# A change to a kernel

A Trainium2 kernel in raw Bass. Each change is traced through the code before it is run; then its result is given, and at the end why.

## The inputs

From the reference program:

~~~python
D_MODEL = 1024
BATCH = 1
SEQ = 512
DEPTH = 1
CHUNK = 64
GMLP_BLOCK = 128
GMLP_WIDTH = D_MODEL
GMLP_GROUPS = 8
GMLP_GROUP_DIM = GMLP_WIDTH // GMLP_GROUPS
MLSTM_HEADS = 4
MLSTM_HEAD_DIM = 256
MLSTM_WIDTH = MLSTM_HEADS * MLSTM_HEAD_DIM
CONV_K = 4
FFN_DIM = 4 * D_MODEL
EPS = 1e-6
OFF_U = 0
OFF_V = OFF_U + GMLP_WIDTH
OFF_Q = OFF_V + GMLP_WIDTH
OFF_K = OFF_Q + MLSTM_WIDTH
OFF_MV = OFF_K + MLSTM_WIDTH
OFF_O = OFF_MV + MLSTM_WIDTH
OFF_I = OFF_O + MLSTM_WIDTH
OFF_F = OFF_I + MLSTM_HEADS
OFF_GA = OFF_F + MLSTM_HEADS
OFF_GB = OFF_GA + D_MODEL
IN_COLS = OFF_GB + D_MODEL
_first_inputs = first_inputs
_narrow_inputs = first_inputs
DEPTH_2 = 2
HEAD_DIM = 64
A_HEADS = 4
DILATED_PATTERNS = ((128, 1), (512, 4), (2048, 16))
WIN_BLOCK = 64
B_HEADS = 8
MLA_Q_LORA = 384
MLA_KV_LORA = 256
MLA_NOPE = 64
MLA_ROPE = 32
MLA_V = 64
ROPE_THETA = 10000.0
C_HEADS = 4
DIFF_QK = 32
DIFF_V = 64
D_FF = 2816
QUERY_BLOCK = 128
NEG_INF = -1e30
def setup_inputs(seed=0):
    out = dict(first_inputs(seed))
    for name, value in second_inputs(seed + 1).items():
        if name != "x":
            out[name + "_2"] = value
    return out
def setup_inputs(seed=0):
    import zlib
    import numpy as np
    out = dict(_drawn_inputs(seed))
    spreads = {}
    factors = {'conv_b': 6.487,
     'ffn1_norm_2': 8.0,
     'mix_norm_2': 8.0,
     'mla_q_norm_2': 8.0,
     'mla_w_uq_2': 5.788,
     'mla_kv_norm_2': 8.0,
     'diff_lambda_q1_2': 8.0,
     'diff_lambda_k1_2': 8.0,
     'diff_lambda_q2_2': 8.0,
     'diff_lambda_k2_2': 8.0,
     'diff_head_norm_2': 41.789,
     'ffn2_norm_2': 8.0,
     'final_norm_2': 8.061}
    for name, (base, spread) in spreads.items():
        noise = np.random.default_rng([zlib.crc32(name.encode()), seed]).standard_normal(out[name].shape)
        drawn = base * np.exp(spread * noise) if base else spread * noise
        out[name] = __import__('jax').numpy.asarray(drawn.astype(out[name].dtype))
    for name, factor in factors.items():
        out[name] = (out[name] * factor).astype(out[name].dtype)
    return out
~~~

## The kernel

This version passes the check below. Parts that the changes do not touch are left out, as marked.

~~~python
import math
from contextlib import ExitStack
import numpy as np
import concourse.bass as bass
from concourse import mybir
F32 = mybir.dt.float32
I32 = mybir.dt.int32
ACT = mybir.ActivationFunctionType
ALU = mybir.AluOpType
AX_X = mybir.AxisListType.X
P = 128
S = 512
ST = S // P
D = 1024
DT = D // P
EPS = 1e-6
TWO_PI = 2.0 * math.pi
HEADS = 4
HEAD_DIM = 256
VT = HEAD_DIM // P
GROUPS = 8
CONV_K = 4
# ... lines 23 to 26 left out
NOPE, ROPE = 64, 32
Q_TILES, KV_TILES = 3, 2
SCALE_A = 64.0**-0.5
SCALE_B = (NOPE + ROPE) ** -0.5
# ... lines 31 to 41 left out
ORDER_1 = (each("ada0", 8) + each("v", 4) + each("u", 4) + each("ga", 4)
           + [x for c in range(8) for x in (("qk", c), ("ada1", c))]
           + each("mv", 2) + each("ada2", 1) + each("mv", 2, 2) + each("ada2", 1, 1)
           + [x for c in range(4) for x in (("o", c), ("ada2", 2 + c))]
# ... lines 46 to 52 stand in the diff
LAYER_CHUNKS = sum(n for _, n in CHUNKS_2)
LAYER_TILES = sum(n for _, n in TILES_2)
assert LAYER_CHUNKS % RING == 0 and LAYER_TILES % BANKS == 0
SHAPES = {"u": (8, 16, 8, 8), "ga": (8, 16, 8, 8), "qk": (8, 16, 16, 8), "o": (8, 16, 8, 8),
          "gb": (8, 16, 8, 8), "out1": (8, 16, 8, 8),
# ... lines 58 to 62 left out
FF_HALF = FF_TILES // 2
FF_QUADS = [list(range(4 * n, 4 * n + 4)) for n in range(FF_HALF // 4)]
DOWN_PAIRS = DT // 2
# ... lines 66 to 69 left out
    for layer in range(LAYERS):
# ... lines 71 to 73 left out
    for name, layer, n, groups in phases:
# ... lines 75 to 89 left out
    at, found = 0, {}
# ... lines 91 to 97 left out
    found, counts, at = {}, {}, 0
# ... lines 99 to 110 left out
COL1 = starts(COLS_1, [])
# ... lines 112 to 115 left out
N_COLS = N_COLS_1 + LAYERS * N_COLS_2
IDENT, SWAP, ONES, MEAN256, HEAD_ONES = range(5)
N_CONSTS = 5
# ... lines 119 to 153 left out
Q_IN, KV_IN, PE_IN, QC_IN, KC_IN, QA_IN, KA_IN = 0, 3, 5, 6, 8, 10, 12
def build(nc: bass.Bass, A: dict, out: bass.AP):
    with ExitStack() as ctx:
# ... lines 157 to 159 left out
        def sem(name):
            if name not in names:
                names[name] = ctx.enter_context(nc.semaphore(name))
            return names[name]
        h = sb("h", [P, DT, S])
        xn = sb("xn", [P, DT, S])
        ring = sb("ring", [P, RING, SLOT_UNITS * UNIT])
        cols = sb("cols", [P, N_COLS])
        rs = sb("rs", [P, S])
        consts = sb("consts_sb", [P, N_CONSTS, P])
        stat = sb("stat", [P, 64])
        mod = sb("mod", [P, 48])
        arena = sb("arena", [P, 33792])
        ps = ctx.enter_context(nc.psum_tensor("ps", [P, 8, S], F32))
        ident, swap, ones = consts[:, IDENT, :], consts[:, SWAP, :], consts[:, ONES, :]
        def part(at, tiles, width=S):
            return arena[:, at:at + tiles * width].rearrange("p (t s) -> p t s", t=tiles)
        merged = part(0, 8)
        qf = part(4096, 8)
        kf = part(8192, 8)
        mv = part(12288, 4, D)
        so = part(16384, 8)
# ... lines 182 to 189 stand in the diff
        bs_row = part(13312, GROUPS, P)
        mix_base = part(14336, GROUPS, P)
        hid1 = part(0, FF_TILES)
        rows = arena[0:4, 26624:26624 + 8 * S].rearrange("p (t s) -> p t s", t=8)
        wif = arena[:, 0:DT * 36].rearrange("p (k m) -> p k m", k=DT)
        gate_b = sb("gate_b", [4, 2])
        gain_a = stat[:, 48:56]
        r_col = stat[:, 56:60]
        cact = stat[:, 0:8]
        gain1 = stat[:, 8:16]
# ... lines 200 to 205 stand in the diff
        bn_mv = sb("bn_mv", [P, ST, 2])
        hid2 = part(0, F_TILES)
        hid_t = arena[:, 11264:19712].rearrange("p (j q s) -> p j q s", j=3, q=F_HALF)
        xn_t = arena[:, 19712:23808].rearrange("p (j q s) -> p j q s", j=4, q=4)
        rq = arena[:, 23808:24320]
        square_of = part(27392, 2)
        gate_w = arena[:, 26624:27392].rearrange("p (b s) -> p b s", b=3)
        up_w = sb("up_w", [P, 1, S])
        hid1_t = arena[:, 16384:25600].rearrange("p (j q s) -> p j q s", j=3, q=12)
        xn1_t = [arena[:, at:at + 4 * HALF].rearrange("p (q s) -> p q s", q=4) for at in (25600, 27392, 28416)]
        sums = arena[:, 29696:33792].rearrange("p (c w) -> p c w", c=2)
# ... lines 217 to 250 left out
        def wait(eng, name, value):
            if not (isinstance(value, int) and value <= 0):
                eng.wait_ge(sem(name), value)
        def wait_chunk(pe, name, c, it=0, per_it=0, layer=0):
            slot, before = chunk(name, c, it, per_it, layer)
            pe.wait_ge(sem(f"landed{slot}"), 16 * before + 16)
        def wait_bank(pe, name, t, it=0, per_it=0, layer=0):
            b, before = bank(name, t, it, per_it, layer)
            wait(pe, f"evacuated{b}", before)
        def wait_evacuated(eng, name, t, it=0, per_it=0, layer=0):
            b, before = bank(name, t, it, per_it, layer)
            eng.wait_ge(sem(f"evacuated{b}"), before + 1)
        def evacuated_count(name, t, layer=0):
            b, before = bank(name, t, 0, 0, layer)
            return sem(f"evacuated{b}"), before + 1
        def evacuated(name, t):
            return sem(f"evacuated{TILE_AT[name, t] % BANKS}")
        def bank_ap(name, t):
            return ps[:, TILE_AT[name, t] % BANKS, :]
# ... lines 270 to 273 left out
        def steps(eng, total, per_body, body, peel=0):
            full = total // per_body
            for it in range(full):
                body(it, range(per_body))
            if total % per_body:
                body(full, range(total % per_body))
        def wait_tile(eng, name, u, it=0, layer=0):
            K, upc, total, per = SHAPES[name]
            it, u = it + u // per, u % per
            unit = u * K + K - 1
            if (unit + 1) % upc == 0:
                slot, before = chunk(name, unit // upc, it, per * K // upc, layer)
                eng.wait_ge(sem(f"used{slot}"), before + 1)
            else:
# ... lines 288 to 299 stand in the diff
                        if k == 0:
                            wait_bank(pe, name, u, it, per, layer)
                        if ready is not None and u == 0:
                            pe.wait_ge(*ready(k))
                        slot = chunk(name, unit // upc, it, per_chunks, layer)[0]
                        w = ring[:, slot, (unit % upc) * UNIT:(unit % upc + 1) * UNIT]
                        mm = nc.tensor.matmul(bank_ap(name, u), w, moving(k), start=(k == 0), stop=(k == K - 1))
                        if (unit + 1) % upc == 0:
                            mm.then_inc(sem(f"used{slot}"), 1)
# ... lines 309 to 315 stand in the diff
                wait_chunk(pe, name, 2 * half + c, layer=layer)
            for st in range(ST):
                wait_bank(pe, name, tile_base + st, layer=layer)
                for k in range(DT):
                    slot = chunk(name, 2 * half + k // 4, 0, 0, layer)[0]
                    w = ring[:, slot, (k % 4) * S:(k % 4 + 1) * S]
                    mm = nc.tensor.matmul(bank_ap(name, tile_base + st), xn[:, k, st * P:(st + 1) * P], w,
                                          start=(k == 0), stop=(k == DT - 1))
                    if st == ST - 1 and k % 4 == 3:
                        mm.then_inc(sem(f"used{slot}"), 1)
                    elif k == DT - 1:
                        mm.then_inc(sem(f"{name}_tile"), 1)
        def wait_token_tile(eng, name, half, st, layer=0, halves=2):
# ... lines 329 to 331 left out
            else:
                eng.wait_ge(sem(f"{name}_tile"), 3 * half + st + 1 + layer * 3 * halves)
# ... lines 334 to 337 left out
        def act_square(act, q, slot_buf, src, scale=1.0):
            wait(act, "sq_added", q - 1)
            nc.scalar.activation(slot_buf, src, ACT.Square, scale=scale).then_inc(sem("sq_made"), 1)
# ... lines 341 to 348 left out
        def pe_norm_sums(pe, last_square):
            pe.wait_ge(sem("sq_added"), last_square)
            for st in range(ST):
                mm = nc.tensor.matmul(ps[:, 7, st:st + 1], ssq[:, st * P:(st + 1) * P], ones[:, 0:1],
                                      start=True, stop=True)
            mm.then_inc(sem("nrm_sum"), 1)
# ... lines 355 to 357 left out
        def dve_norm(dve, n, width):
# ... lines 359 to 363 left out
            for st in range(ST):
                last = nc.vector.tensor_scalar(ssq[:, st * P:(st + 1) * P], ident, nrm[:, 2, st:st + 1], None,
# ... lines 366 to 378 left out
        def _(sp):
            def load_one(name, src, units, total, layer):
                for c in range(total):
                    slot, before = chunk(name, c, 0, 0, layer)
                    wait(sp, f"used{slot}", before)
                    nc.sync.dma_start(ring[:, slot, 0:units * UNIT], src[layer * total + c, :, :])\
                        .then_inc(sem(f"landed{slot}"), 16)
            def load_down(name, src, layer):
                for c in range(3 * DOWN_PAIRS):
                    slot, before = chunk(name, c, 0, 0, layer)
                    cols_c = 4 * len(DOWN_QUADS[c % 3]) * UNIT
                    wait(sp, f"used{slot}", before)
                    nc.sync.dma_start(ring[:, slot, 0:cols_c], src[layer * 3 * DOWN_PAIRS + c, :, 0:cols_c])\
                        .then_inc(sem(f"landed{slot}"), 16)
            for name, c in ORDER_1:
                slot, before = chunk(name, c, 0, 0, 0)
                wait(sp, f"used{slot}", before)
# ... lines 396 to 411 left out
        def _(pool):
            nc.gpsimd.dma_start(cols[:, :], A["cols"]).then_inc(sem("in_cols"), 16)
            nc.gpsimd.dma_start(consts[:, :, :], A["consts"]).then_inc(sem("in_consts"), 16)
# ... lines 415 to 418 left out
            nc.gpsimd.dma_start(bs_row, A["bs_row"]).then_inc(sem("in_mix"), 16)
            nc.gpsimd.dma_start(lam_in[:, :, :, :], A["lam"]).then_inc(sem("in_lam"), 16)
            pool.wait_ge(sem("in_mix"), 32)
            nc.gpsimd.memset(ws_t[P // 2:P, :, 0:P // 2], 0.0).then_inc(sem("ws_masked"), 1)
# ... lines 423 to 429 stand in the diff
            def window(layer, n):
                if n > 2:
                    pool.wait_ge(sem("minima"), UNITS_2 * layer + 2 * (n - 3) + 2)
                nc.gpsimd.dma_start(bias_a(n), A["log_c"][n, :, :, :]).then_inc(sem(f"windows{n % 3}"), 16)
# ... lines 434 to 467 left out
        def _(pe):
            pe.wait_ge(sem("in_consts"), 16)
            pe_norm(pe, 0, 8)
            def ada_columns(g, tiles, bank):
                pe.wait_ge(sem("ada_summed"), g + 1)
                for n in tiles:
                    mm = nc.tensor.matmul(ps[:, bank, n:n + 1], ada_sum[g][:, n * P:(n + 1) * P], ones[:, 0:1],
                                          start=True, stop=True)
                mm.then_inc(sem("ada_columns"), 1)
# ... lines 477 to 479 left out
            for k in range(DT):
                pe.wait_ge(sem("xn1"), k + 1)
                if k == 0:
                    pe.wait_ge(sem("ada_made"), 2)
                mm = nc.tensor.matmul(ps[0:36, 5, :], wif[:, k, :], xn[:, k, :], start=(k == 0), stop=(k == DT - 1))
            mm.then_inc(sem("gates_made"), 1)
# ... lines 486 to 489 left out
            for half in range(2):
                wait(pe, "ws_base", 4 * half)
                nc.tensor.matmul(ps[:, 4, :], ones, ws_t[:, 4 * half:4 * half + 4, :], start=True, stop=True)\
                    .then_inc(sem("ws_sums"), 1)
            for g in range(GROUPS):
                wait_bank(pe, "mix", g)
                pe.wait_ge(sem("v_normed"), ST)
                for nb in range(ST):
                    mm = nc.tensor.matmul(bank_ap("mix", g)[:, nb * P:(nb + 1) * P], v_tok[:, nb, g * P:(g + 1) * P],
                                          ws_t[:, g, :], start=True, stop=True)
                mm.then_inc(sem("mix_tile"), 1)
            pe_product(pe, "ga", lambda k: xn[:, k, :])
            pe.wait_ge(sem("rows_ready"), 1)
            for st in range(ST):
                mm = nc.tensor.matmul(ps[:, 7, st * HEADS:(st + 1) * HEADS], rows[:, 2, st * P:(st + 1) * P],
                                      ident[0:HEADS, 0:HEADS], start=True, stop=True)
            mm.then_inc(sem("a_cols"), 1)
            for n in range(2 * HEADS):
                hd, which = n // 2, n % 2
                wait(pe, "spread_read", n - 1)
                pick = consts[0:HEADS, IDENT, hd:hd + 1].to_broadcast([HEADS, P])
                nc.tensor.matmul(ps[:, 4 + which, :], pick, rows[:, 4 + which, :], start=True, stop=True)\
                    .then_inc(sem("spread"), 1)
            pe_product(pe, "qk", lambda k: xn[:, k, :])
            for half in range(2):
# ... lines 515 to 523 stand in the diff
                    t = ST * hd + j
                    wait_bank(pe, "cell", t)
                    for v in range(VT):
                        mm = nc.tensor.matmul(bank_ap("cell", t)[:, 0:S - j * P],
# ... lines 528 to 564 stand in the diff
                number, chunk_number = SEVEN_AT[name, layer, pair], SEVEN_CHUNK_AT[name, layer, pair * len(groups)]
                bank0 = 4 * (number % 2)
                homes = {"a": (3, 0), "e": (0, 0), "b": (0, 1), "g": (1, 0), "d": (1, 1), "c": (2, 0), "f": (2, 1)}
                opened = set()
                wait(pe, "pair_taken", number - 1)
                read = ahead(bank0) if ahead is not None else {}
                for n, quads in enumerate(groups):
# ... lines 572 to 576 left out
                    places = [(product, i) for product in order for i in range(len(quads))]
                    if by_quads:
                        places = [(product, i) for i in range(len(quads)) for product in order]
                    for product, i in places:
                        at, half = homes[product]
# ... lines 582 to 591 left out
                        if ready is not None:
                            pe.wait_ge(*ready(product, quads[i]))
                        if at in read:
                            pe.wait_ge(*read.pop(at))
                        mm = nc.tensor.matmul(out_ap, w, operand(product, quads[i]), start=at not in opened,
                                              stop=last_chunk and i == len(quads) - 1, skip_group_check=True)
                        opened.add(at)
                        if last_chunk and product == "a" and i == len(quads) - 1:
                            mm.then_inc(sem("pair_a"), 1)
                        elif (product, i) == places[-1]:
                            mm.then_inc(sem(f"used{slot}"), 1)
# ... lines 603 to 622 left out
            def operand_ready(idx):
                def ready(product, quad):
# ... lines 625 to 632 left out
            def ff2_operand(product, q):
                late = q - 12
# ... lines 635 to 670 left out
            for layer in range(LAYERS):
# ... lines 672 to 701 left out
                for t in range(4):
                    wait_bank(pe, "uk", t, layer=layer)
                    for k in range(KV_TILES):
                        w = ring[:, slot, (t * KV_TILES + k) * UNIT:(t * KV_TILES + k + 1) * UNIT]
                        mm = nc.tensor.matmul(bank_ap("uk", t), w, proj[:, KV_IN + k, :], start=(k == 0),
                                              stop=(k == KV_TILES - 1))
                    mm.then_inc(sem("uk_tile"), 1)
                for t in range(ST):
                    wait_bank(pe, "uv", t, layer=layer)
                    for k in range(KV_TILES):
                        w = ring[:, slot, (8 + 4 * k) * UNIT:(12 + 4 * k) * UNIT]
                        mm = nc.tensor.matmul(bank_ap("uv", t), proj[:, KV_IN + k, t * P:(t + 1) * P], w,
                                              start=(k == 0), stop=(k == KV_TILES - 1))
                    mm.then_inc(sem("uv_tile" if t < ST - 1 else f"used{slot}"), 1)
                def scores(n):
# ... lines 717 to 730 left out
                    for u in range(2):
# ... lines 732 to 739 left out
                        mm = nc.tensor.matmul(ps[:, 2 * (n % 2) + u, :], q, k, start=True, stop=True)
                    mm.then_inc(sem("scores"), 1)
                def turn(n):
                    kind, _, i = step(n)
                    for u in ((i % 2,) if kind == "C" else (0, 1)):
# ... lines 745 to 750 left out
                        for kt in range(ST):
                            mm = nc.tensor.transpose(ps[:, 4 + u, kt * P:(kt + 1) * P],
                                                     prob(unit)[:, kt * P:(kt + 1) * P], ident)
                        mm.then_inc(sem(f"turned{4 + u}"), 1)
                def weigh(j):
# ... lines 756 to 759 left out
                    for kt in range(ST):
                        for u in range(2):
# ... lines 762 to 767 left out
                            mm = nc.tensor.matmul(ps[64 * u:64 * u + 64, 6 + j % 2, :], v, probs_t[2 * (j % 2) + u][:, kt, :],
# ... lines 769 to 772 left out
                    for i in range(ST):
                        for u in range(2):
                            mm = nc.tensor.matmul(ps[64 * u:64 * u + 64, 4, i * P:(i + 1) * P],
                                                  inv_p[:, j % 2, u, i:i + 1].to_broadcast([P, 64]), ident,
                                                  start=True, stop=True)
                    mm.then_inc(sem("turned4"), 1)
                def head_sums(c):
                    pe.wait_ge(sem("head_sq"), 2 * layer + c + 1)
                    wait(pe, "copied5", TURNS[1] * layer + TURN["head", c])
# ... lines 782 to 800 left out
        def _(act):
            act.wait_ge(sem("in_cols"), 16)
            nc.scalar.activation(cact, cols[:, COL1["c"]:COL1["c"] + DT], ACT.Silu).then_inc(sem("cact"), 1)
# ... lines 804 to 807 left out
            act.wait_ge(sem("ada_made"), 2)
            for k in range(DT):
                act.wait_ge(sem("scaled1"), k + 1)
                nc.scalar.activation(xn[:, k, :], xn[:, k, :], ACT.Identity, bias=mod[:, k:k + 1])\
                    .then_inc(sem("xn1"), 1)
            for half in range(2):
                for st in range(ST):
                    t = ST * half + st
                    wait_token_tile(act, "v", half, st)
                    nc.scalar.activation(v_tok[:, st, half * S:(half + 1) * S], bank_ap("v", t), ACT.Gelu_apprx_tanh)\
                        .then_inc(evacuated("v", t), 1)
            for t in range(8):
# ... lines 820 to 827 stand in the diff
            nc.scalar.activation(rows[:, 2, :], rows[:, 2, :], ACT.Exp, scale=-1.0)
            act.drain()
            nc.scalar.activation(rows[:, 2, :], rows[:, 2, :], ACT.Ln, bias=1.0).then_inc(sem("f_log"), 1)
            act.wait_ge(sem("m_rows"), 1)
            nc.scalar.activation(rows[:, 5, :], rows[:, 5, :], ACT.Exp, scale=-1.0).then_inc(sem("rows_ready"), 1)
            for t in range(8):
                wait_tile(act, "ga", t)
                wait(act, "ga_used", t - 3)
                nc.scalar.activation(tmp[:, t % 4, :], bank_ap("ga", t), ACT.Sigmoid)\
# ... lines 837 to 854 stand in the diff
            for t in range(8):
                wait_tile(act, "gb", t)
# ... lines 857 to 875 stand in the diff
                wait_evacuated(act, "out1", t)
                act_square(act, SQUARES["n2", 0] + t, tmp[:, t % 2, :], h[:, t, :])
            act_norm(act, 1)
            for k in range(DT):
                act.wait_ge(sem("scaled2"), k + 1)
                nc.scalar.activation(xn[:, k, :], xn[:, k, :], ACT.Identity, bias=mod[:, 24 + k:25 + k])\
                    .then_inc(sem("xn2"), 1)
            def take_first(number):
                act.wait_ge(sem("pair_a"), number + 1)
                wait(act, "pair_taken", number)
                nc.scalar.activation(gate_w[:, 2, :], ps[:, 4 * (number % 2) + 3, 0:HALF], ACT.Copy)\
# ... lines 887 to 889 left out
            def gained(tiles, gain):
                for u in tiles:
                    nc.scalar.activation(xn[:, u, :], h[:, u, :], ACT.Copy, scale=gain(u)).then_inc(sem("xg"), 1)
# ... lines 893 to 905 left out
            def root(name, layer, dst):
                act.wait_ge(sem("row_recip"), ROW_AT[name, layer] + 1)
                nc.scalar.activation(dst, dst, ACT.Sqrt).then_inc(sem("row_root"), 1)
            def ffn(tag, layer, gain):
                at = 2 * layer + (tag == "b")
                for p in range(F_TILES):
                    take_first(SEVEN_AT["up_" + tag, layer, p])
                    if p == 0:
                        root(tag, layer, rs[:, :])
                        if at == 0:
                            nc.scalar.activation(rq, rq, ACT.Sqrt).then_inc(sem("row_root"), 1)
# ... lines 917 to 934 left out
            for layer in range(LAYERS):
# ... lines 936 to 960 left out
                for t in range(6):
                    wait_tile(act, "uq", t, 0, layer)
                    if t > 1:
                        hd = 2 * t - 4
                        nc.scalar.activation(q_b[0:64, hd, :], bank_ap("uq", t)[0:64], ACT.Copy, scale=SCALE_B)
                        last = nc.scalar.activation(q_b[64:128, hd + 1, :], bank_ap("uq", t)[64:128], ACT.Copy,
                                                    scale=SCALE_B)
                    else:
                        last = nc.scalar.activation(qr[:, t, :], bank_ap("uq", t), ACT.Copy, scale=SCALE_B)
# ... lines 970 to 982 left out
                def exps(n):
                    kind, g, i = step(n)
                    j = pair_of(n)
                    for u in range(2):
                        unit = 2 * n + u
                        act.wait_ge(sem("minima"), UNITS_2 * layer + unit + 1)
                        dst = prob(unit)
# ... lines 990 to 993 left out
                        nc.scalar.activation(dst, ps[:, 2 * (n % 2) + u, :] if kind == "B" else dst, ACT.Exp,
                                             bias=minima[:, unit % 8:unit % 8 + 1], scale=1.0 if kind == "B" else -1.0,
                                             accum_out=total).then_inc(sem("exps"), 1)
# ... lines 997 to 1034 left out
        def _(dve):
            nc.vector.memset(ssq[:, :], 0.0)
            nc.vector.memset(rs[:, :], 0.0)
            def ada_chunk(g, k):
                name = f"ada{g}"
                slot, before = chunk(name, k, 0, 0, 0)
                dve.wait_ge(sem(f"landed{slot}"), 16 * before + 16)
                w = ring[:, slot, 0:2 * D]
                if k == 0:
                    last = nc.vector.tensor_scalar(ada_sum[g], w, cact[:, 0:1], None, ALU.mult)
                else:
                    last = nc.vector.scalar_tensor_tensor(ada_sum[g], w, cact[:, k:k + 1], ada_sum[g], ALU.mult, ALU.add)
                last.then_inc(sem(f"used{slot}"), 1)
                drained = dve.drain()
                if k == DT - 1:
                    drained.then_inc(sem("ada_summed"), 1)
            def ada_take(count, bank, at, n):
                dve.wait_ge(sem("ada_columns"), count)
# ... lines 1053 to 1055 left out
                    .then_inc(sem("ada_made"), 1)
# ... lines 1057 to 1099 left out
            nc.vector.reciprocal(nrm[:, 1, :], nrm[:, 0, :]).then_inc(sem("v_var"), 1)
            dve.wait_ge(sem("v_root"), 1)
# ... lines 1102 to 1133 left out
            for g in range(GROUPS):
                dve.wait_ge(sem("mix_tile"), g + 1)
                base = mix_base[:, g:g + 1, :].to_broadcast([P, ST, P])
                nc.vector.scalar_tensor_tensor(merged[:, g, :].rearrange("p (b t) -> p b t", b=ST),
                                               bank_ap("mix", g).rearrange("p (b t) -> p b t", b=ST),
                                               cols[:, COL1["ln_g"] + g:COL1["ln_g"] + g + 1], base,
                                               ALU.mult, ALU.add).then_inc(evacuated("mix", g), 1)
# ... lines 1141 to 1149 left out
            for t in range(16):
                wait_tile(dve, "qk", t % 8, t // 8)
                wait(dve, "qk_silu", t - 3)
                acc, src = tmp[:, t % 4, :], bank_ap("qk", t % 8)
                def tap(j, t=t):
                    return cols[:, COL1["conv_w"] + 16 * j + t:COL1["conv_w"] + 16 * j + t + 1]
                nc.vector.tensor_scalar(acc, src, tap(CONV_K - 1), cols[:, COL1["conv_b"] + t:COL1["conv_b"] + t + 1],
                                        ALU.mult, ALU.add)
                for back in range(1, CONV_K):
                    dve.drain()
                    last = nc.vector.scalar_tensor_tensor(acc[:, back:S], src[:, 0:S - back], tap(CONV_K - 1 - back),
                                                          acc[:, back:S], ALU.mult, ALU.add)
                last.then_inc(evacuated("qk", t % 8), 1)
                if t % 2:
# ... lines 1164 to 1245 stand in the diff
                                               ALU.mult, ALU.add).then_inc(evacuated("out1", t), 1)
                dve_add_square(dve, SQUARES["n2", 0] + t, tmp[:, t % 2, :])
            def next_sums(chunk_number):
                name, layer, c, quads = SEVEN_CHUNKS[chunk_number]
# ... lines 1250 to 1261 left out
                nc.vector.tensor_tensor(s4, a12, s2, ALU.subtract).then_inc(sem("summed"), 1)
# ... lines 1263 to 1283 left out
            def operand_sums(b11, b12, b21, b22, t3, t2, t4, ready):
                nc.vector.tensor_tensor(t3, b22, b12, ALU.subtract).then_inc(*ready[0])
# ... lines 1286 to 1300 left out
            def hid1_sums(q):
                r, late = q + FF_HALF, q - 12
# ... lines 1303 to 1326 left out
            for p in range(DOWN_PAIRS):
                c = SEVEN_CHUNK_AT["ff2", 0, p * len(FF_QUADS)]
                last = p == DOWN_PAIRS - 1
# ... lines 1330 to 1640 left out
    K = w.shape[0] // P
# ... lines 1642 to 1644 left out
    K = w.shape[0] // P
    t = w.reshape(K, P, -1, P).transpose(0, 2, 1, 3)
    chunks = np.zeros((len(pairs) * len(groups), P, 16 * P), np.float32)
    for c, ((m0, m1), group) in enumerate((p, g) for p in pairs for g in groups):
# ... lines 1649 to 1652 left out
    K = w.shape[0] // P
# ... lines 1654 to 1680 left out
        for layer in range(LAYERS):
# ... lines 1682 to 1690 left out
    order = np.concatenate([b0 + np.arange(384), b0 + 384 + np.arange(256), kpe, c0 + np.arange(512),
                            a0 + np.arange(512)])
# ... lines 1693 to 1696 left out
    for layer in range(LAYERS):
# ... lines 1698 to 1710 left out
    half = ROPE // 2
# ... lines 1712 to 1718 left out
    for scale, odd in ((SCALE_A, 0), (SCALE_C, 1)):
        parts += [np.repeat([[-scale / SLOPES[2 * (2 * t + u) + odd]] for u in range(2)], 64, axis=0) for t in range(2)]
    for layer in range(LAYERS):
# ... lines 1722 to 1729 left out
    consts = np.zeros((P, N_CONSTS, P), np.float32)
    i = np.arange(P)
    consts[i, IDENT, i] = 1.0
# ... lines 1733 to 1755 left out
~~~

## The check

Each version is built for the chip and then run in the instruction-level simulator with its race detector on. The run must end, and the outputs must be finite and agree with the reference within bounds. A version can fail by a data race, a semaphore race, a deadlock, NaN or inf, wrong values, a read of memory that it has not written, or a refusal by the build. The simulator fills memory that was never written with NaN and refuses most reads of bytes that still belong to an earlier tile.

## Change 1, to the kernel above

~~~diff
--- before.py
+++ after.py
@@ -46,7 +46,7 @@
            + [("gb", 0), ("ada2", 6), ("gb", 1), ("ada2", 7), ("gb", 2), ("gb", 3)]
            + each("out1", 4) + each("ff1", 16) + each("ff2", 16))
 TILES_1 = [("v", 8), ("u", 8), ("mix", 8), ("ga", 8), ("qk", 16), ("mv", 8), ("o", 8),
-           ("gb", 8), ("cell", 16), ("out1", 8)]
+           ("cell", 4), ("gb", 8), ("cell", 12), ("out1", 8)]
 CHUNKS_2 = [("up_a", 22), ("down_a", 12), ("in", 7), ("in_v", 2), ("uq", 2), ("ukv", 1), ("out2", 4),
             ("up_b", 22), ("down_b", 12)]
 TILES_2 = [("in_v", 4), ("uq", 4), ("turn", 1), ("uq", 2), ("turn", 1), ("uk", 4), ("uv", 4), ("out2", 8)]
@@ -182,8 +182,9 @@
         tmp = part(20480, 4)
         neg_m = part(22528, 4)
         e_mt = part(24576, 4)
-        cell_s = part(26624, 4)
-        cell_w = part(28672, 4)
+        def cell_w(hd, j):
+            at = (30720, 32000, 26624, 28672)[hd] + (0, 512, 896, 1152)[j]
+            return arena[:, at:at + S - j * P]
         v_tok = part(4096, 4, D)
         gu = kf
         ws_t = part(12288, GROUPS, P)
@@ -200,6 +201,7 @@
         gain2 = stat[:, 16:24]
         ada_sum = [arena[:, at:at + 2 * D] for at in (26624, 26624, 28672)]
         a_col = stat[:, 24:40].rearrange("p (t h) -> p t h", t=ST)
+        mv_mean = stat[:, 40:56].rearrange("p (t h) -> p t h", t=ST)
         ssq = sb("ssq", [P, S])
         nrm = sb("nrm", [P, 3, ST])
         bn = sb("bn", [P, ST, 2, 6])
@@ -288,12 +290,16 @@
                 mids = [x for x in range(per) if (x * K + K) % upc]
                 all_mids = sum(1 for x in range(total) if (x * K + K) % upc)
                 eng.wait_ge(sem(f"{name}_tile"), mids.index(u) + 1 + it * len(mids) + layer * all_mids)
-        def pe_product(pe, name, moving, layer=0, ready=None, between=None):
+        def pe_product(pe, name, moving, layer=0, ready=None, between=None, late=None):
             K, upc, total, per = SHAPES[name]
             per_chunks = per * K // upc
             def body(it, places):
-                for u in places:
-                    for k in range(K):
+                order = [[(u, k) for k in range(K)] for u in places]
+                if late is not None:
+                    order[:2] = [[(u, k) for u in (0, 1) for k in range(late)],
+                                 [(u, k) for u in (0, 1) for k in range(late, K)]]
+                for group in order:
+                    for u, k in group:
                         unit = u * K + k
                         if unit % upc == 0:
                             wait_chunk(pe, name, unit // upc, it, per_chunks, layer)
@@ -309,7 +315,7 @@
                         elif k == K - 1:
                             mm.then_inc(sem(f"{name}_tile"), 1)
                     if between is not None:
-                        between(it * per + u)
+                        between(it * per + group[-1][0])
             steps(nc.tensor, total, per, body)
         def pe_token_product(pe, name, half, tile_base, layer=0):
             for c in range(2):
@@ -423,7 +429,7 @@
             for hd in range(HEADS):
                 for j in range(ST):
                     pool.wait_ge(sem("cell_exp"), ST * hd + j + 1)
-                    nc.gpsimd.affine_select(out=cell_w[:, j, 0:P], in_=cell_w[:, j, 0:P],
+                    nc.gpsimd.affine_select(out=cell_w(hd, j)[:, 0:P], in_=cell_w(hd, j)[:, 0:P],
                                             compare_op=ALU.is_ge, fill=0.0, base=0,
                                             pattern=[[1, P]], channel_multiplier=-1)\
                         .then_inc(sem("cell_masked"), 1)
@@ -515,9 +521,6 @@
                 pe_token_product(pe, "mv", half, ST * half)
             ada_columns(1, range(16), 6)
             pe_product(pe, "o", lambda k: xn[:, k, :])
-            pe_product(pe, "gb", lambda k: xn[:, k, :])
-            pe.wait_ge(sem("ada_made"), 3)
-            ada_columns(2, range(16), 6)
             pe.wait_ge(sem("qk_silu"), 16)
             def cell_scores(hd):
                 for j in range(ST):
@@ -528,37 +531,41 @@
                                               kf[:, VT * hd + v, j * P:(j + 1) * P],
                                               qf[:, VT * hd + v, j * P:S], start=(v == 0), stop=(v == VT - 1))
                     mm.then_inc(sem("cell_tile"), 1)
-            def cell_sums(hd):
-                wait(pe, "cell_h", VT * hd)
+            def cell_values(hd):
                 for v in range(VT + 1):
+                    if v < VT:
+                        wait(pe, "cell_gated", VT * (hd - 1) + v + 1)
+                    else:
+                        wait(pe, "cell_floor", hd)
                     for j in range(ST):
                         if v == 0:
                             wait_evacuated(pe, "cell", ST * hd + j)
                         w = mv[:, j, hd * HEAD_DIM + v * P:hd * HEAD_DIM + (v + 1) * P] if v < VT else ones
-                        mm = nc.tensor.matmul(ps[:, 4 + v, j * P:S], w, cell_s[:, j, 0:S - j * P],
+                        mm = nc.tensor.matmul(ps[:, 4 + v, j * P:S], w, cell_w(hd, j),
                                               start=(j == 0), stop=(j == ST - 1))
-                mm.then_inc(sem("cell_sums"), 1)
-            def cell_norm(hd):
-                mean = consts[:, MEAN256, :]
-                pe.wait_ge(sem("cell_h"), VT * hd + VT)
+                    mm.then_inc(sem("cell_values" if v < VT else "cell_sums"), 1)
+            def cell_squares(hd):
                 wait(pe, "cell_var_read", hd)
                 for v in range(VT):
-                    mm = nc.tensor.matmul(ps[:, 7, :], mean, qf[:, VT * hd + v, :], start=(v == 0), stop=(v == VT - 1))
-                mm.then_inc(sem("cell_mean"), 1)
-                pe.wait_ge(sem("cell_sq"), VT * hd + VT)
-                for v in range(VT):
-                    mm = nc.tensor.matmul(ps[:, 7, :], mean, tmp[:, v, :], start=(v == 0), stop=(v == VT - 1))
+                    pe.wait_ge(sem("cell_sq"), VT * hd + v + 1)
+                    mm = nc.tensor.matmul(ps[:, 7, :], consts[:, MEAN256, :], tmp[:, (VT * hd + v) % 4, :],
+                                          start=(v == 0), stop=(v == VT - 1))
                 mm.then_inc(sem("cell_var"), 1)
-            for t in range(ST, 2 * ST):
-                wait_evacuated(pe, "mv", t)
             cell_scores(0)
+            pe_product(pe, "gb", lambda k: xn[:, k, :])
+            pe.wait_ge(sem("ada_made"), 3)
+            ada_columns(2, range(16), 6)
+            pe.wait_ge(sem("mv_centred"), ST * HEADS)
+            pe.wait_ge(sem("spread_read"), 2 * HEADS)
+            pe.wait_ge(sem("a_cols_read"), 1)
             for hd in range(HEADS):
                 if hd + 1 < HEADS:
                     cell_scores(hd + 1)
-                cell_sums(hd)
-                cell_norm(hd)
-            pe.wait_ge(sem("merged_ready"), DT)
-            pe_product(pe, "out1", lambda k: merged[:, k, :])
+                if hd == 0:
+                    pe.wait_ge(sem("ada_made"), 4)
+                cell_values(hd)
+                cell_squares(hd)
+            pe_product(pe, "out1", lambda k: merged[:, k, :], 0, lambda k: (sem("merged_ready"), k + 1), None, 6)
             pe_norm(pe, 1, 16)
             pe.wait_ge(sem("xn2"), DT)
             def seven(name, layer, pair, groups, operand, ready=None, order="aebdgcf", by_quads=False, ahead=None):
@@ -820,8 +827,9 @@
                 wait_tile(act, "u", t)
                 nc.scalar.activation(gu[:, t, :], bank_ap("u", t), ACT.Gelu_apprx_tanh)\
                     .then_inc(evacuated("u", t), 1)
-            act.wait_ge(sem("v_var"), 1)
-            nc.scalar.activation(nrm[:, 2, :], nrm[:, 1, :], ACT.Sqrt).then_inc(sem("v_root"), 1)
+                if t == 2:
+                    act.wait_ge(sem("v_var"), 1)
+                    nc.scalar.activation(nrm[:, 2, :], nrm[:, 1, :], ACT.Sqrt).then_inc(sem("v_root"), 1)
             act.wait_ge(sem("lam_dots"), 2 * LAYERS)
             nc.scalar.activation(lam_s[:, :], lam_s[:, :], ACT.Exp).then_inc(sem("lam_exp"), 1)
             act.wait_ge(sem("f_abs"), 1)
@@ -837,18 +845,32 @@
                     .then_inc(evacuated("ga", t), 1)
             for n in range(2 * HEADS):
                 act.wait_ge(sem("spread"), n + 1)
-                dst = (neg_m, e_mt)[n % 2]
-                nc.scalar.activation(dst[:, n // 2, :], ps[:, 4 + n % 2, :], ACT.Copy).then_inc(sem("spread_read"), 1)
+                if n % 2 == 0:
+                    last = nc.scalar.activation(neg_m[:, n // 2, :], ps[:, 4, :], ACT.Copy)
+                else:
+                    last = nc.scalar.activation(e_mt[:, n // 2, :], ps[:, 5, :], ACT.Square, scale=EPS**0.5)
+                last.then_inc(sem("spread_read"), 1)
             for t in range(16):
                 wait_evacuated(act, "qk", t)
                 dst = qf[:, t, :] if t < 8 else kf[:, t - 8, :]
                 nc.scalar.activation(dst, tmp[:, t % 4, :], ACT.Silu).then_inc(sem("qk_silu"), 1)
+            def cell_exp(hd):
+                for j in range(ST):
+                    act.wait_ge(sem("cell_arg"), ST * hd + j + 1)
+                    nc.scalar.activation(cell_w(hd, j), cell_w(hd, j), ACT.Exp).then_inc(sem("cell_exp"), 1)
+            cell_exp(0)
+            cell_exp(1)
             for half in range(2):
                 for st in range(ST):
                     t = ST * half + st
                     wait_token_tile(act, "mv", half, st)
-                    nc.scalar.activation(mv[:, st, half * S:(half + 1) * S], bank_ap("mv", t), ACT.Copy)\
-                        .then_inc(evacuated("mv", t), 1)
+                    for n in range(2):
+                        hd = 2 * half + n
+                        last = nc.scalar.activation(mv[:, st, hd * HEAD_DIM:(hd + 1) * HEAD_DIM],
+                                                    bank_ap("mv", t)[:, n * HEAD_DIM:(n + 1) * HEAD_DIM], ACT.Copy,
+                                                    accum_out=mv_mean[:, st, hd:hd + 1])
+                    last.then_inc(evacuated("mv", t), 1)
+            cell_exp(2)
             for t in range(8):
                 wait_tile(act, "o", t)
                 nc.scalar.activation(so[:, t, :], bank_ap("o", t), ACT.Sigmoid).then_inc(evacuated("o", t), 1)
@@ -857,19 +879,14 @@
                 wait(act, "gb_used", t - 3)
                 nc.scalar.activation(tmp[:, t % 4, :], bank_ap("gb", t), ACT.Sigmoid)\
                     .then_inc(evacuated("gb", t), 1)
-            def cell_exp(hd):
-                for j in range(ST):
-                    act.wait_ge(sem("cell_arg"), ST * hd + j + 1)
-                    w = cell_w[:, j, 0:S - j * P]
-                    nc.scalar.activation(w, w, ACT.Exp).then_inc(sem("cell_exp"), 1)
-            cell_exp(0)
+            cell_exp(3)
+            act.wait_ge(sem("gb_used"), 8)
             for hd in range(HEADS):
-                if hd + 1 < HEADS:
-                    cell_exp(hd + 1)
                 for v in range(VT):
-                    act.wait_ge(sem("cell_centred"), VT * hd + v + 1)
-                    nc.scalar.activation(tmp[:, v, :], qf[:, VT * hd + v, :], ACT.Square).then_inc(sem("cell_sq"), 1)
-            for hd in range(HEADS):
+                    act.wait_ge(sem("cell_values"), VT * hd + v + 1)
+                    nc.scalar.activation(tmp[:, (VT * hd + v) % 4, :], ps[:, 4 + v, :], ACT.Square).then_inc(sem("cell_sq"), 1)
+                act.wait_ge(sem("cell_sums"), hd + 1)
+                nc.scalar.activation(neg_m[:, hd, :], ps[:, 6, :], ACT.Square, scale=EPS**0.5).then_inc(sem("cell_floor"), 1)
                 act.wait_ge(sem("cell_recip"), hd + 1)
                 nc.scalar.activation(e_mt[:, hd, :], e_mt[:, hd, :], ACT.Sqrt).then_inc(sem("cell_root"), 1)
             for t in range(DT):
@@ -1164,82 +1181,79 @@
                     dve.wait_ge(sem("spread"), 2 * HEADS)
                     ada_chunk(1, t // 2)
             dve.wait_ge(sem("a_cols"), 1)
-            nc.vector.tensor_copy(stat[:, 24:40], ps[:, 7, 0:ST * HEADS])
+            nc.vector.tensor_copy(stat[:, 24:40], ps[:, 7, 0:ST * HEADS]).then_inc(sem("a_cols_read"), 1)
             dve.drain()
-            for k in range(3):
+            def cell_args(hd):
+                for j in range(ST):
+                    nc.vector.tensor_scalar(cell_w(hd, j), neg_m[:, hd, j * P:S], a_col[:, j, hd:hd + 1],
+                                            0.0, ALU.add, ALU.min).then_inc(sem("cell_arg"), 1)
+            def centre(half):
+                for st in range(ST):
+                    wait_evacuated(dve, "mv", ST * half + st)
+                means = mv_mean[:, :, 2 * half:2 * half + 2]
+                nc.vector.tensor_scalar(means, means, 1.0 / HEAD_DIM, None, ALU.mult)
+                dve.drain()
+                for hd in (2 * half, 2 * half + 1):
+                    for st in range(ST):
+                        values = mv[:, st, hd * HEAD_DIM:(hd + 1) * HEAD_DIM]
+                        nc.vector.tensor_scalar(values, values, mv_mean[:, st, hd:hd + 1], None, ALU.subtract)\
+                            .then_inc(sem("mv_centred"), 1)
+            def cell_weights(hd):
+                for j in range(ST):
+                    t = ST * hd + j
+                    dve.wait_ge(sem("cell_tile"), t + 1)
+                    dve.wait_ge(sem("cell_masked"), t + 1)
+                    nc.vector.scalar_tensor_tensor(cell_w(hd, j), bank_ap("cell", t)[:, 0:S - j * P], HEAD_DIM**-0.5,
+                                                   cell_w(hd, j), ALU.mult, ALU.mult).then_inc(evacuated("cell", t), 1)
+            dve.wait_ge(sem("spread_read"), 2 * HEADS)
+            cell_args(0)
+            cell_args(1)
+            for k in range(2):
                 ada_chunk(2, k)
+            centre(0)
+            ada_chunk(2, 2)
             ada_take(3, 6, 16, 16)
+            cell_args(2)
+            centre(1)
             for k in range(3, 6):
                 ada_chunk(2, k)
+            cell_weights(0)
             for t in range(8):
                 wait_evacuated(dve, "gb", t)
                 wait_evacuated(dve, "o", t)
-                nc.vector.tensor_tensor(so[:, t, :], so[:, t, :], tmp[:, t % 4, :], ALU.mult)\
-                    .then_inc(sem("gb_used"), 1)
+                nc.vector.scalar_tensor_tensor(so[:, t, :], so[:, t, :], cols[:, COL1["hn_g"] + t:COL1["hn_g"] + t + 1],
+                                               tmp[:, t % 4, :], ALU.mult, ALU.mult).then_inc(sem("gb_used"), 1)
                 if t in (1, 3):
                     ada_chunk(2, 6 + t // 2)
             ada_take(4, 6, 32, 16)
             nc.vector.scalar_tensor_tensor(gain2, mod[:, 32:40], 1.0, cols[:, COL1["norm2"]:COL1["norm2"] + 8],
                                            ALU.add, ALU.mult)
-            dve.wait_ge(sem("spread_read"), 2 * HEADS)
-            def cell_args(hd):
-                for j in range(ST):
-                    nc.vector.tensor_scalar(cell_w[:, j, 0:S - j * P], neg_m[:, hd, j * P:S], a_col[:, j, hd:hd + 1],
-                                            0.0, ALU.add, ALU.min).then_inc(sem("cell_arg"), 1)
-            def cell_weights(hd):
-                wait(dve, "cell_sums", hd)
-                for j in range(ST):
-                    t = ST * hd + j
-                    dve.wait_ge(sem("cell_tile"), t + 1)
-                    dve.wait_ge(sem("cell_masked"), t + 1)
-                    nc.vector.scalar_tensor_tensor(cell_s[:, j, 0:S - j * P], bank_ap("cell", t)[:, 0:S - j * P],
-                                                   HEAD_DIM**-0.5, cell_w[:, j, 0:S - j * P], ALU.mult, ALU.mult)\
-                        .then_inc(evacuated("cell", t), 1)
+            cell_args(3)
             def cell_out(hd):
-                dve.wait_ge(sem("cell_sums"), hd + 1)
-                nc.vector.tensor_copy(tmp[:, 2, :], ps[:, 6, :])
-                dve.drain()
-                nc.vector.scalar_tensor_tensor(tmp[:, 3, :], tmp[:, 2, :], -1.0, tmp[:, 2, :], ALU.mult, ALU.max)
-                dve.drain()
-                nc.vector.tensor_tensor(tmp[:, 2, :], tmp[:, 3, :], e_mt[:, hd, :], ALU.max)
-                dve.drain()
-                nc.vector.reciprocal(tmp[:, 3, :], tmp[:, 2, :])
-                dve.drain()
-                for v in range(VT):
-                    nc.vector.tensor_tensor(qf[:, VT * hd + v, :], ps[:, 4 + v, :], tmp[:, 3, :], ALU.mult)\
-                        .then_inc(sem("cell_h"), 1)
-                dve.wait_ge(sem("cell_mean"), hd + 1)
-                for v in range(VT):
-                    nc.vector.tensor_tensor(qf[:, VT * hd + v, :], qf[:, VT * hd + v, :], ps[:, 7, :], ALU.subtract)\
-                        .then_inc(sem("cell_centred"), 1)
-                dve.wait_ge(sem("cell_var"), hd + 1)
-                nc.vector.tensor_scalar(tmp[:, 2, :], ps[:, 7, :], EPS, None, ALU.add)\
-                    .then_inc(sem("cell_var_read"), 1)
-                dve.drain()
-                nc.vector.reciprocal(e_mt[:, hd, :], tmp[:, 2, :]).then_inc(sem("cell_recip"), 1)
-                dve.drain()
-            cell_args(0)
-            cell_weights(0)
-            for hd in range(HEADS):
-                if hd + 1 < HEADS:
-                    dve.drain()
-                    cell_args(hd + 1)
-                    cell_weights(hd + 1)
-                cell_out(hd)
-            for hd in range(HEADS):
-                dve.wait_ge(sem("cell_root"), hd + 1)
                 for v in range(VT):
                     t = VT * hd + v
-                    nc.vector.scalar_tensor_tensor(qf[:, t, :], qf[:, t, :],
-                                                   cols[:, COL1["hn_g"] + t:COL1["hn_g"] + t + 1], e_mt[:, hd, :],
-                                                   ALU.mult, ALU.mult)
-                dve.drain()
+                    dve.wait_ge(sem("cell_sq"), t + 1)
+                    nc.vector.tensor_tensor(qf[:, t, :], ps[:, 4 + v, :], so[:, t, :], ALU.mult)\
+                        .then_inc(sem("cell_gated"), 1)
+                dve.wait_ge(sem("cell_floor"), hd + 1)
+                nc.vector.tensor_tensor(e_mt[:, hd, :], e_mt[:, hd, :], neg_m[:, hd, :], ALU.max)
+                dve.drain()
+                dve.wait_ge(sem("cell_var"), hd + 1)
+                nc.vector.scalar_tensor_tensor(e_mt[:, hd, :], ps[:, 7, :], 1e-36, e_mt[:, hd, :], ALU.max, ALU.add)\
+                    .then_inc(sem("cell_var_read"), 1)
+                dve.drain()
+                nc.vector.reciprocal(e_mt[:, hd, :], e_mt[:, hd, :]).then_inc(sem("cell_recip"), 1)
+                dve.wait_ge(sem("cell_root"), hd + 1)
                 for t in (VT * hd, VT * hd + 1):
-                    nc.vector.tensor_tensor(qf[:, t, :], qf[:, t, :], so[:, t, :], ALU.mult)
+                    nc.vector.tensor_tensor(qf[:, t, :], qf[:, t, :], e_mt[:, hd, :], ALU.mult)
                 dve.drain()
                 for t in (VT * hd, VT * hd + 1):
                     nc.vector.tensor_tensor(merged[:, t, :], merged[:, t, :], qf[:, t, :], ALU.add)\
                         .then_inc(sem("merged_ready"), 1)
+            for hd in range(HEADS):
+                if hd + 1 < HEADS:
+                    cell_weights(hd + 1)
+                cell_out(hd)
             for t in range(8):
                 wait_tile(dve, "out1", t)
                 nc.vector.scalar_tensor_tensor(h[:, t, :], bank_ap("out1", t), mod[:, 16 + t:17 + t], h[:, t, :],
~~~

### Trace

1. Hunks in order.
 - `TILES_1`: `cell` splits into 4 before `gb` and 12 after.
 - `cell_s` goes; `cell_w(hd, j)` gets a place per head in `arena`.
 - `mv_mean` takes `stat[:, 40:56]`.
 - `pe_product` gains `late`.
 - Pool masks `cell_w(hd, j)`.
 - PE: `cell_scores(0)` moves before `gb`; new `cell_values`, `cell_squares`; `out1` gets `ready` and `late=6`.
 - ACT: `v_root` moves into the `u` loop; `e_mt` becomes a scaled square; `mv` evacuates per head with `accum_out`; `cell_exp` spreads out; new squares and floor.
 - DVE: `a_cols_read`, `centre`, reordered `cell_args`/`cell_weights`, new `cell_out`.

2. Does `cell_w` fit? Widths are 512, 384, 256, 128, offsets 0, 512, 896, 1152, so 1280 per head without overlap. Head 0 is 30720–32000, head 1 32000–33280, head 2 26624–27904, head 3 28672–29952; `arena` ends at 33792. All fit.

3. Are those bytes free when written? Heads 0 and 1 lie above `rows` and `ada_sum`, which both end at 30720; the printed `sums` there serves the later feed-forward part. Head 2 covers `ada_sum[1]` and rows 0–2: `cell_args(2)` follows `ada_take(3, 6, 16, 16)`, whose wait on `ada_columns` follows the PE reads of group 1; the rows were read before `spread` reached 8. Head 3 covers `ada_sum[2]`, and `cell_args(3)` follows `ada_take(4, ...)`. Where `bias_a` lies is left out.

4. `mv_mean` overlaps `gain_a` (48–56). Its last use is `centre(1)`; the write of `gain_a` is left out and cannot be judged. Each mean column is written by `accum_out` before `centre` waits on that tile's evacuation. Both activations of a tile run on ACT, whose queue the Trainium skill calls strict FIFO, and `last.then_inc` sits on the second. The means are scaled by 1/256, then `dve.drain()`, then used as pointer scalars. 4 tiles × 2 heads × 2 halves gives `mv_centred` = 16 = `ST * HEADS`.

5. Ring banks. The explicit use of banks 4–7 and tiles over `TILE_AT % BANKS` point to four ring banks; the definition is left out. Preceding counts are multiples of four. `cell` 0–3 follow `o` 4–7; `gb` 0–3 follow `cell` 0–3; `cell` 4–7 follow `gb` 4–7. The repeated name in the list already occurs for `uq` in `TILES_2`. Evacuation counters change owner (ACT, DVE, ACT, DVE), but PE's `wait_bank` comes between each increment and the next tile, so increments on a bank are ordered.

6. Is there a cycle before the head loop? DVE: args 0 and 1, `ada_chunk(2, 0..1)`, `centre(0)`, chunk 2, take 3, args 2, `centre(1)`, chunks 3–5, weights 0, `gb`. ACT: silu 16, exp 0, exp 1, `mv`, exp 2, `o`, `gb`, exp 3.
 - Exp 0 and 1 need args that need only `spread_read` 8, which ACT signals before its silus. ACT then reaches `mv`, releasing PE's half 1; `ada_columns(1)` follows, so take 3 and args 2 proceed and exp 2 is met.
 - Chunk `ada2` 2 lies after `mv` 2, 3 and `o` 0 in `ORDER_1`; the `mv` slots are freed by PE without needing `centre`. PE does `o` while DVE takes chunks 3–5.
 - `cell_scores(0)` needs `o` evacuated. Weights 0 needs `cell_tile` 4 and `cell_masked` 4, supplied by exp 0 and Pool. That frees banks for `gb`; chunks 6, 7 fall at t = 1, 3, as before.
 - Exp 3 needs take 4, thus `ada_columns(2)` after PE's `gb`, whose eight tiles ACT evacuates before exp 3. No cycle.

7. Head loop, hd = 0. `cell_values(0)`: the waits are 2·(−1)+1 = −1, 0 and 0, skipped. Banks 4 and 5 were read by ACT under `spread_read` 8, bank 6 by take 4 under `ada_made` 4, bank 7 under `a_cols_read`; PE waits for all four. ACT squares bank 4 after `cell_values` 1, and DVE reads bank 4 only after `cell_sq` 1. ACT and DVE therefore never collide on a bank.

8. hd = 1: `cell_scores(2)` needs `cell` 4–7 evacuated; DVE does `cell_weights(1)` before `cell_out(0)`. Values v = 0 wait for `cell_gated` 1, v = 1 for 2, the ones product for `cell_floor` 1, squares for `cell_var_read` 1: exactly the previous head's readers of banks 4, 5, 6, 7. hd = 3: gated 5 and 6, floor 3, var read 3; no further scores. Progress holds.

9. `tmp` reuse: hd = 0 uses slots 0, 1; hd = 1 uses 2, 3; hd = 2 returns to 0. ACT has by then passed `cell_recip` 2, and DVE signals that after `cell_var` 2, so PE's reads are over. The first square follows `gb_used` 8, which also completes the `so` writes before `cell_out` reads them.

10. Could `qf` be overwritten too early? `cell_gated` writes head hd's tiles, and PE's scores for that head are over, as `cell_weights(hd)` waited for `cell_tile`. `neg_m[hd]` is overwritten by ACT after `cell_exp(3)`, which waited for all sixteen `cell_arg`. In `cell_out`, max, drain, add, drain, reciprocal, wait on `cell_root`, product, drain and merge cover each DVE read-after-write.

11. Algebra. Centred values give zero-mean numerators, so bank 7 holds var(num) with `MEAN256`. The old form num/n · (var/n² + EPS)^−½ equals num · (var + EPS·n²)^−½, with n² = max(sum², e²). The floor is `EPS**0.5` squared on both, then `ALU.max`; the added term is var clamped at 1e-36, so the reciprocal stays finite. `hn_g` and both sigmoids are in `so`. Overflow of e² would need m below about −50; the printed inputs give no sign of that.

12. `late=6`: group one is u0 k0–5 and u1 k0–5; group two is u0 k6–7 and u1 k6–7. Units 0 and 15 still open and close chunk 0, u0 k7 raises `out1_tile`, and each accumulation has its own bank. `ready` acts on u = 0; u1 k6 comes after u0 k7 has waited for `merged_ready` 8. For other products the order is unchanged.

13. The `v_root` move: ACT waits for `v_var` after three `u` tiles. The DVE lines leading to `v_var` are partly left out; its visible inputs are `v` tiles, evacuated before `u`.

14. Operand legality: the new `scalar_tensor_tensor` reads only bank 7 from PSUM, and gating reads one bank plus SBUF. Pool touches SBUF only.

15. Weighing: no printed line yields a fault. The riskiest new access is PE overwriting bank 4 for the next head while DVE may still read it; `wait(pe, "cell_gated", VT * (hd - 1) + v + 1)` closes it. Residual doubt lies in unseen users of `stat[:, 48:56]` and the upper arena. The forecast is a pass.

Verdict before the run: it passes the check (chance of passing: 81 in 100).

### Result

The version passed the check. It also gave the right result on a Trainium2 chip.

## Why change 1 passed

A near version failed with a data race:

~~~text
PsumBankConflict: PSUM bank conflict (core 0): Activation READ(ps) and the earlier DVE READ(ps) both use PSUM bank 4, partitions 0-31, and nothing orders them: the earlier instruction is DVE instruction #245 and engine Activation is only synchronized with DVE instructions through #240.
Prior Instruction I-11920 : DVE TensorTensor wait:S[cell_values]>=1 out=[dt.float32@arena_set+4096:[[33792, 128], [1, 512]]] in=[dt.float32@ps_set+2048:[[4096, 128], [1, 512]], dt.float32@arena_set+16384:[[33792, 128], [1, 512]]] op=AluOpType.mult  update:S[cell_gated]++1
[cut]
~~~

From that version to this one:

~~~diff
--- before.py
+++ after.py
@@ -535,5 +535,4 @@
                 for v in range(VT + 1):
                     if v < VT:
-                        wait(pe, "cell_sq", VT * (hd - 1) + v + 1)
                         wait(pe, "cell_gated", VT * (hd - 1) + v + 1)
                     else:
@@ -1234,5 +1233,5 @@
                 for v in range(VT):
                     t = VT * hd + v
-                    dve.wait_ge(sem("cell_values"), t + 1)
+                    dve.wait_ge(sem("cell_sq"), t + 1)
                     nc.vector.tensor_tensor(qf[:, t, :], ps[:, 4 + v, :], so[:, t, :], ALU.mult)\
                         .then_inc(sem("cell_gated"), 1)
~~~

The tight place is the value banks in the head loop. `cell_values` fills `ps[:, 4 + v, :]`, and two engines then read it: ACT for `ACT.Square` and DVE for the product with `so`. The PSUM page says two engines on one bank and quadrant collide even when both only read, so the two reads need an order.

This version chains them. ACT waits for `cell_values` and signals `cell_sq`. DVE starts at `dve.wait_ge(sem("cell_sq"), t + 1)` and signals `cell_gated`. PE refills the bank for the next head after `wait(pe, "cell_gated", VT * (hd - 1) + v + 1)`. That one wait covers both readers, since DVE's read comes after ACT's.

In the near version DVE waited for `cell_values` instead, the same signal that frees ACT. PE waited for `cell_sq` and `cell_gated`, which protected the refill but left the two reads unordered. The message names that pair: an Activation read and the DVE TensorTensor with `wait:S[cell_values]>=1`, both on bank 4. Its output at `arena_set+4096` on a row of 33792 elements is the `qf` product. The rule comes from the skill page and the message.

The trace in hindsight. The forecast was right. Step 7 decided it: ACT squares after `cell_values` 1, DVE reads after `cell_sq` 1, so the two reads never meet on a bank. Step 8 closed the refill; step 15 ranked that refill riskiest, while the near version broke on the two reads, which step 7 had closed.

No step of the trace is shown false by the printed lines.

Steps 3, 4, 5 and 13 rested on left-out lines: `bias_a`, the `gain_a` write, the bank count and the lead to `v_var`. The pass settles them for the simulator. Overflow in step 11 is settled for the test's inputs.

To carry over. When a change lets two engines read one PSUM bank and quadrant, check that the second reader is ordered after the first reader (here by waiting on its signal) and not only after the producer, and that the refill is ordered after both reads.
